# A change to a kernel

A Trainium2 kernel in Tile. Each change is traced through the code before it is run; then its result is given, and at the end why.

## The inputs

From the reference program:

~~~python
D_MODEL = 1024
BATCH = 1
SEQ = 512
DEPTH = 1
DEC_BATCH = 1
DEC_SEQ = 1024
PAST_LEN = 128
N_FOURIER_GROUPS = 4
FOURIER_GROUP_DIM = 128
FOURIER_WIDTH = N_FOURIER_GROUPS * FOURIER_GROUP_DIM
N_RET_HEADS = 8
RET_QK_DIM = 64
RET_V_DIM = 128
RET_QK_WIDTH = N_RET_HEADS * RET_QK_DIM
RET_V_WIDTH = N_RET_HEADS * RET_V_DIM
CHUNK = 128
ROPE_THETA = 10000.0
D_FF = 2816
CONV_WIDTH = 3
NORM_EPS = 1e-6
GN_EPS = 1e-5
IN_SPLITS = [FOURIER_WIDTH, RET_QK_WIDTH, RET_QK_WIDTH, RET_V_WIDTH, RET_V_WIDTH, D_MODEL, D_MODEL]
IN_WIDTH = sum(IN_SPLITS)
kernel_name = "hybrid_fnet_retention_convglu_encoder"
_drawn_inputs = setup_inputs
def setup_inputs(seed: int = 0) -> dict:
    key = jax.random.key(seed)
    ks = jax.random.split(key, 16)
    f32 = jnp.float32
    gamma0 = 1.0 - 2.0 ** (-5.0 - np.arange(N_RET_HEADS, dtype=np.float32))
    logit0 = jnp.asarray(np.log(gamma0 / (1.0 - gamma0)).astype(np.float32))
    decay_logit = logit0[None, None, :] + 0.05 * jax.random.normal(ks[7], (DEPTH, 2, N_RET_HEADS), f32)
    return {
        "x_prompt": jax.random.normal(ks[0], (BATCH, SEQ, D_MODEL), f32),
        "x_sample": jax.random.normal(ks[1], (DEC_BATCH, DEC_SEQ, D_MODEL), f32),
        "norm1_g": 1.0 + 0.02 * jax.random.normal(ks[2], (DEPTH, D_MODEL), f32),
        "w_in": jax.random.normal(ks[3], (DEPTH, D_MODEL, IN_WIDTH), f32) * D_MODEL ** -0.5,
        "w_four_proj": jax.random.normal(ks[4], (DEPTH, FOURIER_WIDTH, D_MODEL), f32) * FOURIER_WIDTH ** -0.5,
        "w_ret_proj": jax.random.normal(ks[5], (DEPTH, RET_V_WIDTH, D_MODEL), f32) * RET_V_WIDTH ** -0.5,
        "w_out": jax.random.normal(ks[6], (DEPTH, D_MODEL, D_MODEL), f32) * D_MODEL ** -0.5,
        "ret_decay_logit": decay_logit,
        "norm2_g": 1.0 + 0.02 * jax.random.normal(ks[8], (DEPTH, D_MODEL), f32),
        "w_up": jax.random.normal(ks[9], (DEPTH, D_MODEL, 2 * D_FF), f32) * D_MODEL ** -0.5,
        "conv_w": jax.random.normal(ks[10], (DEPTH, CONV_WIDTH, D_FF), f32) * CONV_WIDTH ** -0.5,
        "conv_b": 0.01 * jax.random.normal(ks[11], (DEPTH, D_FF), f32),
        "w_down": jax.random.normal(ks[12], (DEPTH, D_FF, D_MODEL), f32) * D_FF ** -0.5,
        "final_norm_g": 1.0 + 0.02 * jax.random.normal(ks[13], (D_MODEL,), f32),
    }
def setup_inputs(seed=0):
    import zlib
    import numpy as np
    out = dict(_drawn_inputs(seed))
    spreads = {}
    factors = {'norm1_g': 3.409, 'norm2_g': 4.077, 'conv_b': 23.395, 'final_norm_g': 7.509}
    for name, (base, spread) in spreads.items():
        noise = np.random.default_rng([zlib.crc32(name.encode()), seed]).standard_normal(out[name].shape)
        drawn = base * np.exp(spread * noise) if base else spread * noise
        out[name] = __import__('jax').numpy.asarray(drawn.astype(out[name].dtype))
    for name, factor in factors.items():
        out[name] = (out[name] * factor).astype(out[name].dtype)
    return out
~~~

## The kernel

This version passes the check below. Parts that the changes do not touch are left out, as marked.

~~~python
from contextlib import ExitStack
import numpy as np
import concourse.bass as bass
from concourse import mybir
F32 = mybir.dt.float32
F32R = mybir.dt.float32r
AF = mybir.ActivationFunctionType
ALU = mybir.AluOpType
PSUM = bass.MemoryType.PSUM
DRAM = bass.MemoryType.DRAM
P = 128
KD = 8
TC = 512
FF = 22
HEADS = 8
EPS = 1e-6
GN_EPS = 1e-5
LOG2E = 1.4426950408889634
SEQS = ((0, 4, 0, 1), (4, 8, 1, 2))
SL_F, SL_GA, SL_GRET, SL_QKV, SL_GB = 0, 4, 12, 20, 36
SL_RP, SL_WO, SL_DL = 44, 52, 60
N_SLABS = 62
DN_GROUPS = ((0, 2), (2, 5), (5, 8), (8, 11))
OPS = ("A11", "S1", "S2", "A12", "S3", "S4", "A22")
C_ID, C_CS, C_POS, C_SEL, C_END = 0, 128, 256, 260, 388
R_A1, R_A2, R_COS, R_SIN, R_END = 0, 128, 256, 512, 1024
V_G1, V_G2, V_GF, V_CW, V_CB, V_DL, V_END = 0, 8, 16, 24, 90, 112, 128
def emit(ctx, tc, x, wsl, wup, wdq, wd0, wfour, tab, cst, rcst, vec, out):
    nc = tc.nc
    const = ctx.enter_context(tc.tile_pool(name="const", bufs=1))
    dram = ctx.enter_context(tc.tile_pool(name="spill", bufs=1, space=DRAM))
    uctx, wctx = ExitStack(), ExitStack()
    upool = uctx.enter_context(tc.tile_pool(name="u", bufs=24))
    psp = ctx.enter_context(tc.tile_pool(name="ps", bufs=8, space=PSUM))
    def bank(cols=512):
        t = psp.tile([P, 512], F32, name="bank", tag="bank")
        return t if cols == 512 else t[:, :cols]
    cs = const.tile([P, C_END], F32, name="cs")
    vc = const.tile([P, V_END], F32, name="vc")
    ones = const.tile([P, 1], F32, name="ones")
    nc.gpsimd.memset(ones, 1.0)
    warm = const.tile([P, 1], F32, name="warm")
    nc.scalar.activation(warm, ones, AF.Identity)
    mhalf = const.tile([P, 8], F32, name="mhalf")
    nc.gpsimd.memset(mhalf, -0.5)
    two = const.tile([P, 1], F32, name="two")
    nc.gpsimd.memset(two, 2.0)
    ident = cs[:, C_ID:C_ID + P]
    nc.sync.dma_start(vc, vec)
    def spill(name):
        return dram.tile([P, TC], F32, name=name, tag=name)
# ... lines 52 to 55 left out
    def utile(kind, dtype=F32R):
        return upool.tile([P, TC], dtype, name=kind, tag=kind)
    def split(h, l, src):
        nc.scalar.copy(h, src)
        nc.vector.tensor_tensor(l, src, h.bitcast(F32), op=ALU.subtract)
    state = {"ww": (1152, 1032)}
    def tmp(name):
        pool, tag, bufs = state["tmp"]
        return pool.tile([P, TC], F32, name=name, tag=tag, bufs=bufs)
    def wtiles():
        wpool = state["w"]
        wide, cols = state["ww"]
        r = wpool.tile([P, wide], F32, name="wr", tag="wr", bufs=2)
        state["turn"] += 1
        pool, n = (state["wx"], 1) if state["wx"] and state["turn"] % 5 == 4 or state["turn"] < 0 else (wpool, 4)
        return (r, *(pool.tile([P, cols], F32R, name=x, tag=x, bufs=n) for x in ("wl", "wh")))
    def slab(src, cols=1024):
        r, l, h = wtiles()
        nc.sync.dma_start(r[:, :cols], src)
        split(h[:, :cols], l[:, :cols], r[:, :cols])
        return h, l
    def slab_piece(src, k, r, hl):
        if r is None:
            r, *lh = wtiles()
            hl = lh[::-1]
        c = slice(k * 256, (k + 1) * 256)
        nc.sync.dma_start(r[:, c], src[:, c])
        split(hl[0][:, c], hl[1][:, c], r[:, c])
        return r, hl
    def wslab(i):
        return slab(wsl[i])
    def mm3(o, lh, ll, rh, rl, first, last, go_on=False):
        nc.tensor.matmul(o, lh, rh, start=first, stop=False, skip_group_check=go_on)
        nc.tensor.matmul(o, ll, rh, start=False, stop=False, skip_group_check=go_on)
        nc.tensor.matmul(o, lh, rl, start=False, stop=last, skip_group_check=go_on)
    def proj_steps(ps, w, act):
        for k in range(KD):
            c = slice(k * P, (k + 1) * P)
            mm3(ps, w[0][:, c], w[1][:, c], act[0][k], act[1][k], k == 0, k == KD - 1)
            if k in (2, 5):
                yield
    def proj(w, act):
        ps = bank()
        for _ in proj_steps(ps, w, act):
            pass
        return ps
    def rstd_cols(acc, n=4):
        ps = bank(n)
        for c in range(n):
            nc.tensor.matmul(ps[:, c:c + 1], acc[:, c * P:(c + 1) * P], ones, start=True, stop=True)
        v = const.tile([P, 4], F32, name="nv", tag="nv", bufs=1)[:, :n]
        r = const.tile([P, 4], F32, name="nr", tag="nr", bufs=9)[:, :n]
        nc.vector.tensor_scalar(v, ps, 1.0 / 1024.0, EPS, op0=ALU.mult, op1=ALU.add)
        nc.gpsimd.tensor_tensor(r, v, mhalf[:, 0:n], op=ALU.pow)
        return r
    def rstd_rows(r, n=4):
        ps = bank()
        for c in range(n):
            nc.tensor.matmul(ps[:, c * P:(c + 1) * P], r[:, c:c + 1].broadcast_to([P, P]), ident,
                             start=True, stop=True)
        return ps
    class SumSq:
        def __init__(self, first=None, pool=False):
            self.acc, self.first, self.pool = None, first, pool
        def add(self, src, pool=False):
            sq = (self.first if self.acc is None and self.first is not None else tmp("sq"))[:, :src.shape[1]]
            if self.pool or pool:
                nc.gpsimd.tensor_tensor(sq, src, src, op=ALU.mult)
            else:
                nc.scalar.activation(sq, src, AF.Square)
            if self.acc is None:
                self.acc = sq
            else:
                (nc.gpsimd if self.pool else nc.vector).tensor_tensor(self.acc, self.acc, sq, op=ALU.add)
    state["w"] = wctx.enter_context(tc.tile_pool(name="w", bufs=4, reuse_waits="tile"))
    bctx = ExitStack()
    rc = bctx.enter_context(tc.tile_pool(name="rc", bufs=1, reuse_waits="tile"))
    state.update(wx=bctx.enter_context(tc.tile_pool(name="wx", bufs=1, reuse_waits="tile")), turn=-1)
    fctx = ExitStack()
    pqp = fctx.enter_context(tc.tile_pool(name="pq", bufs=1, side="right", reuse_waits="tile"))
    f1ctx = ExitStack()
    fp = f1ctx.enter_context(tc.tile_pool(name="f1", bufs=13, side="right", reuse_waits="tile"))
    state["tmp"] = fp, "f2", 13
    u = [None] * 3
    rcol, rrow = [None] * 3, [None] * 3
    class Prep:
        def __init__(self, t):
            self.t = t
            self.ss = SumSq(rc.tile([P, R_END], F32, name="rs", tag="rs")[:, :TC] if t == 0 else None, t == 2)
            self.xs = []
            u[t] = ([], [])
        def fetch(self):
            k = len(self.xs)
            if self.t == 1:
                xs = tmp("xs")
            else:
                xs = pqp.tile([P, 516], F32, name="xs", tag=f"pq1{k // 4}{k // 2 % 2}{'hl'[k % 2]}")[:, :TC]
            nc.sync.dma_start(xs, x[self.t, len(self.xs)])
            self.xs.append(xs)
        def scale(self):
            k = len(u[self.t][0])
            xs = self.xs[k]
            g = vc[:, V_G1 + k:V_G1 + k + 1]
            h, l = utile("uh"), utile("ul")
            nc.scalar.activation(h, xs, AF.Identity, scale=g)
            nc.vector.scalar_tensor_tensor(l, xs, g, h.bitcast(F32), op0=ALU.mult, op1=ALU.subtract)
            u[self.t][0].append(h)
            u[self.t][1].append(l)
        def square(self, k):
            self.ss.add(self.xs[k], self.t == 1 and k % 2 == 1)
            self.xs[k] = None
        def cols(self):
            rcol[self.t] = rstd_cols(self.ss.acc)
        def rows(self):
            ps = rstd_rows(rcol[self.t])
            rrow[self.t] = rc.tile([P, TC], F32, name=f"rrow{self.t}")
            nc.scalar.copy(rrow[self.t], ps)
    def f_slab(pr, kk):
        return wslab(SL_F + 2 * pr + kk)
    def f_mm(ps, g, t, k):
        c = slice((k % 4) * 256 + g % 2 * P, (k % 4) * 256 + (g % 2 + 1) * P)
        w = wf[g // 2][k // 4]
        mm3(ps, w[0][:, c], w[1][:, c], u[t][0][k], u[t][1][k], k == 0, k == KD - 1)
    ft = {}
    def f_evac(t, g, ps):
        ft[t, g] = fp.tile([P, TC], F32, name="ft", tag="f2")
        nc.scalar.copy(ft[t, g], ps)
    def f_proj(t, g):
        ps = bank()
        for k in range(KD):
            f_mm(ps, g, t, k)
        f_evac(t, g, ps)
    pq = {}
    z64 = [[fp.tile([P, n, 4], F32R, name=f"z64{i}{n}", bufs=1) for i in range(2)] for _, n, _, _ in SEQS]
    def channel_dft(si, pr):
        c0, ncs, t0, nt = SEQS[si]
        zt = []
        for c2 in range(ncs // 2):
            ps = bank()
            zh = fp.tile([P, 512], F32R, name="zh", tag="f2")
            zl = fp.tile([P, 512], F32R, name="zl", tag="f2")
            for j in range(2):
                c = 2 * c2 + j
                b = slice(j * 256, (j + 1) * 256)
                o = ps[:, b].rearrange("p (q g j) -> p q g j", q=2, g=2)
                for gi in range(2):
                    src = ft[t0 + c // 4, 2 * pr + gi]
                    nc.tensor.matmul(o[:, :, gi], src[:, (c % 4) * P:(c % 4 + 1) * P],
                                     cs[:, C_CS:C_CS + P], start=True, stop=True)
            for j in range(2):
                c = 2 * c2 + j
                b = slice(j * 256, (j + 1) * 256)
                r = rcol[t0 + c // 4][:, c % 4:c % 4 + 1]
                nc.scalar.activation(zh[:, b], ps[:, b], AF.Identity, scale=r)
                nc.vector.scalar_tensor_tensor(zl[:, b], ps[:, b], r, zh.bitcast(F32)[:, b],
                                               op0=ALU.mult, op1=ALU.subtract)
            for z, zz in ((zh, z64[si][0]), (zl, z64[si][1])):
                nc.vector.tensor_copy(zz[:, 2 * c2:2 * c2 + 2, 2 * pr:2 * pr + 2],
                                      z.bitcast(F32).rearrange("p (c q x) -> p c q x", c=2, q=2)[:, :, 1, 0:128:64])
            zt.append((zh, zl))
        return zt
    def sequence_dft(si, zts):
        c0, ncs, t0, nt = SEQS[si]
        spans = nt
        acc = {pr: [[bank(258) for _ in range(spans)] for _ in range(2)] for pr in zts}
        acc64 = [bank(258) for _ in range(spans)] if 1 in zts else []
        per = 4 // (2 * spans)
        for c in range(ncs):
            if c % per == 0:
                th, tl = slab(tab[si * 2 + c // per], 1032)
            b = (c % 2) * 256
            for pr, zt in zts.items():
                zh, zl = zt[c // 2]
                for q in range(2):
                    for s in range(spans):
                        col = ((c % per) * 2 * spans + q * spans + s) * 258
                        m = slice(b + q * P, b + (q + 1) * P)
                        args = (th[:, col:col + 258], tl[:, col:col + 258], c == 0, c == ncs - 1)
                        mm3(acc[pr][q][s], zh[:, m], zl[:, m], *args)
                        if q == 0 and pr == 1:
                            mm3(acc64[s][0:4], z64[si][0][:, c], z64[si][1][:, c], *args)
            yield
        w = spans * 258
        for pr in zts:
            for q in range(2):
                h, l = (pqp.tile([P, w], F32R, name=f"pq{x}", tag=f"pq{si}{pr}{q}{x}") for x in "hl")
                for s in range(spans):
                    m = slice(s * 258, (s + 1) * 258)
                    split(h[:, m], l[:, m], acc[pr][q][s])
                pq[si, pr, q] = h, l
        if not acc64:
            return
        m64 = fp.tile([P, 516], F32, name="m64", tag="m64", bufs=1)
        n64 = pqp.tile([P, w], F32R, name=f"n64{si}")
        for s in range(spans):
            nc.scalar.copy(m64[0:4, s * 258:(s + 1) * 258], acc64[s][0:4])
        for s in range(spans):
            m = slice(s * 258, (s + 1) * 258)
            ps = bank(258)
            nc.tensor.matmul(ps, cs[0:4, C_SEL:C_SEL + P], m64[0:4, m], start=True, stop=True)
            nc.scalar.copy(n64[:, m], ps)
            nc.vector.tensor_tensor(n64[32:64, m], ps[32:64], n64.bitcast(F32)[32:64, m], op=ALU.subtract)
        pq[si, 64] = n64
    def gate(pool, tag, ps, t, bufs=None):
        sg = pool.tile([P, TC], F32, name="sg", tag=tag, bufs=bufs)
        nc.vector.tensor_tensor(sg, ps, rrow[t], op=ALU.mult)
        nc.scalar.activation(sg, sg, AF.Sigmoid)
        return sg
    def gb_main(ns, pool, tag, bufs=None):
        for n in ns:
            wgb = wslab(SL_GB + n)
            for t in range(3):
                ps = bank()
                for _ in proj_steps(ps, wgb, u[t]):
                    yield
                sg = gate(pool, tag, ps, t, bufs)
                nc.scalar.dma_start(sb_d[n][t], sg)
                yield
    preps = [Prep(t) for t in range(3)]
    wf = [[None] * 2 for _ in range(2)]
    raw = [None] * 2
    for k in range(4):
        preps[0].fetch()
        for pr in range(2):
            raw[pr], wf[pr][0] = slab_piece(wsl[SL_F + 2 * pr], k, raw[pr], wf[pr][0])
        preps[0].scale()
    for kk in range(4):
        preps[0].fetch()
    for pr in range(2):
        wf[pr][1] = f_slab(pr, 1)
    state["turn"] = -N_SLABS
    for k in range(4):
        preps[0].scale()
    for k in range(KD):
        preps[1].fetch()
    nc.sync.dma_start(cs, cst)
    for k in range(KD):
        preps[0].square(k)
    fps = [bank() for _ in range(4)]
    for k in range(KD):
        for g in range(4):
            f_mm(fps[g], g, 0, k)
    preps[0].cols()
    for g in range(4):
        f_evac(0, g, fps[g])
    for k in range(KD):
        preps[1].scale()
        preps[1].square(k)
    def small(name, cols=16):
        return rc.tile([P, cols], F32, name=name)
    dl = vc[:, V_DL:V_DL + 16]
    a = const.tile([P, 16], F32, name="nv", tag="nv", bufs=1)
    e, z, z2, pl = (fp.tile([P, 16], F32, name=n, bufs=1) for n in ("de", "dz", "dz2", "dp"))
    nc.vector.scalar_tensor_tensor(a, dl, -1.0, dl, op0=ALU.mult, op1=ALU.max)
    nc.vector.tensor_scalar(a, a, -LOG2E, None, op0=ALU.mult)
    nc.gpsimd.tensor_tensor(e, two.broadcast_to([P, 16]), a, op=ALU.pow)
    for k in range(KD):
        preps[2].fetch()
    f_proj(1, 0)
    z00 = channel_dft(0, 0)
    f_proj(1, 1)
    z01 = channel_dft(0, 1)
    preps[1].cols()
    for k in range(KD):
        preps[2].scale()
    for i, _ in enumerate(sequence_dft(0, {0: z00, 1: z01})):
        preps[2].square(2 * i)
        preps[2].square(2 * i + 1)
    f_proj(2, 0)
    nc.vector.tensor_scalar(z, e, 2.0, None, op0=ALU.add)
    nc.vector.reciprocal(z2, z)
    nc.vector.tensor_tensor(z, e, z2, op=ALU.mult)
    nc.vector.tensor_tensor(z2, z, z, op=ALU.mult)
    nc.vector.tensor_scalar(pl, z2, 2.0 / 19.0, None, op0=ALU.mult)
    for m in (17, 15, 13, 11, 9, 7, 5, 3):
        nc.vector.scalar_tensor_tensor(pl, pl, 2.0 / m, z2, op0=ALU.add, op1=ALU.mult)
    nc.vector.scalar_tensor_tensor(pl, pl, 2.0, z, op0=ALU.add, op1=ALU.mult)
    nc.vector.tensor_scalar(z, dl, 0.0, None, op0=ALU.min)
    nc.vector.tensor_tensor(z, z, pl, op=ALU.subtract)
    f_proj(2, 1)
    preps[2].cols()
    l2 = const.tile([P, 16], F32, name="nv", tag="nv", bufs=1)
    nc.vector.tensor_scalar(l2, z, LOG2E, None, op0=ALU.mult)
    ex = rc.tile([P, 2, 2, 8], F32, name="ex")
    for which in range(2):
        for d in range(2):
            col = C_POS + 2 * which + d
            nc.vector.tensor_scalar(ex[:, which, d], l2[:, 8 * d:8 * d + 8], cs[:, col:col + 1],
                                    0.0 if which else -3.0, op0=ALU.mult, op1=ALU.add)
    qk_dec = rc.tile([P, 2, 2, 8], F32, name="qk_dec")
    gx = small("gx", 8)
    nc.vector.tensor_scalar(gx[0:64], l2[0:64, 0:8], 128.0, None, op0=ALU.mult)
    nc.vector.tensor_scalar(gx[64:128], l2[64:128, 8:16], 128.0, None, op0=ALU.mult)
    g128 = small("g128", 8)
    nc.gpsimd.tensor_tensor(g128, two.broadcast_to([P, 8]), gx, op=ALU.pow)
    nc.gpsimd.tensor_tensor(qk_dec.rearrange("p a b c -> p (a b c)"), two.broadcast_to([P, 32]),
                            ex.rearrange("p a b c -> p (a b c)"), op=ALU.pow)
    rs = rc.tile([P, R_END], F32, name="rs", tag="rs")
    nc.sync.dma_start(rs, rcst)
    decD, decT = {}, {}
    def decay_d(hp):
        D = rc.tile([P, 2, P], F32, name="D", tag="D", bufs=4)
        for i in range(2):
            h = 2 * hp + i
            nc.vector.tensor_scalar(D[:, i], rs[:, R_A1:R_A1 + P], l2[:, h:h + 1], None, op0=ALU.mult)
            nc.vector.scalar_tensor_tensor(D[:, i], rs[:, R_A2:R_A2 + P], l2[:, 8 + h:9 + h], D[:, i],
                                           op0=ALU.mult, op1=ALU.add)
        D = D.rearrange("p h n -> p (h n)")
        decD[hp] = D
        for q in range(4):
            m = slice(64 * q, 64 * (q + 1))
            nc.gpsimd.tensor_tensor(D[:, m], two.broadcast_to([P, 64]), D[:, m], op=ALU.pow)
    def decay_t(hp):
        TD = rc.tile([P, 2, P], F32, name="TD", tag="TD", bufs=2)
        ps = bank(256)
        for i in range(2):
            h = 2 * hp + i
            nc.vector.tensor_copy(TD[:, i].rearrange("p (d j) -> p d j", d=2),
                                  qk_dec[:, 0, :, h].unsqueeze(2).broadcast_to([P, 2, 64]))
            nc.tensor.transpose(ps[:, i * P:(i + 1) * P], TD[:, i], ident)
        decT[hp] = TD.rearrange("p h n -> p (h n)")
        nc.vector.tensor_copy(decT[hp], ps)
    z10 = channel_dft(1, 0)
    for hp in range(4):
        decay_d(hp)
    todo = [(t, g) for g in (2, 3) for t in (1, 2)]
    for i, _ in enumerate(sequence_dft(1, {0: z10})):
        if i % 2 == 0 and todo:
            f_proj(*todo.pop(0))
    state["turn"] = -1
    for q in preps:
        q.rows()
    z11 = channel_dft(1, 1)
    fill = gb_main(range(1), fp, "f2", 13)
    next(fill)
    for _ in sequence_dft(1, {1: z11}):
        next(fill, None)
    list(fill)
    f1ctx.close()
    f2ctx = ExitStack()
    f2 = f2ctx.enter_context(tc.tile_pool(name="f2", bufs=2, side="right", reuse_waits="tile"))
    for n in range(KD):
        ra, wl, wh = wtiles()
        rb = ra[:, 640:1152]
        nc.sync.dma_start(ra, wfour[n])
        nc.vector.tensor_tensor(ra[:, 0:256], ra[:, 0:256], rb[:, 0:256], op=ALU.add)
        nc.vector.tensor_tensor(ra[:, 256:512], ra[:, 256:512], rb[:, 256:512], op=ALU.subtract)
        split(wh[:, :640], wl[:, :640], ra[:, :640])
        nc.vector.tensor_copy(wh[64:96, 512:640], wl[64:96, 512:640])
        br = f2.tile([P, 3 * TC], F32, name="br", tag="br")
        for si, (c0, ncs, t0, nt) in enumerate(SEQS):
            S = nt * TC
            b = br[:, t0 * TC:t0 * TC + S]
            for s in range(nt):
                m = slice(s * 258, (s + 1) * 258)
                pe, po = bank(258), bank(258)
                for q, ps in ((1, po), (0, pe)):
                    for pr in range(2):
                        c = slice((2 * q + pr) * P, (2 * q + pr + 1) * P)
                        h, l = pq[si, pr, q]
                        mm3(ps, wh[:, c], wl[:, c], h[:, m], l[:, m], pr == 0, q == 1 and pr == 1)
                    if q == 0:
                        nc.tensor.matmul(ps, wh[:, 512:640], pq[si, 64][:, m], start=False, stop=True)
                ob = f2.tile([P, 258], F32, name="ob", tag="ob")
                nc.scalar.copy(ob, po)
                lo = s * 258
                hi = min(lo + 258, S // 2 + 1)
                nc.vector.tensor_tensor(b[:, lo:hi], pe[:, :hi - lo], ob[:, :hi - lo], op=ALU.add)
                rl, rh = max(lo, 1), min(hi, S // 2)
                nc.vector.tensor_tensor(b[:, S - rl:S - rh:-1], pe[:, rl - lo:rh - lo], ob[:, rl - lo:rh - lo],
                                        op=ALU.subtract)
        wga = wslab(SL_GA + n)
        for t in range(3):
            sg = gate(f2, "sga", proj(wga, u[t]), t)
            nc.vector.tensor_tensor(sg, sg, br[:, t * TC:(t + 1) * TC], op=ALU.mult)
            nc.sync.dma_start(ma_d[n][t], sg)
# ... lines 432 to 434 left out
    def drive(main):
        for _ in main:
            for sd in list(sides):
                if next(sd, sides) is sides:
                    sides.remove(sd)
    rctx = ExitStack()
    rp = rctx.enter_context(tc.tile_pool(name="ret", bufs=2, side="right", reuse_waits="tile"))
    qbds = []
    for i in range(2):
        qbd = rp.tile([P, 2, P], F32, name=f"qbd{i}", tag=f"qbd{i}", bufs=1)
        nc.gpsimd.memset(qbd, 0.0)
        qbds.append(qbd)
    turn = [0]
    class Seq:
        def __init__(self, hp, si):
            self.hp, self.si = hp, si
            self.S, self.qd, self.os = {}, {}, {}
            self.st = None
        def s_tile(self, c):
            if c not in self.S:
                self.S[c] = rp.tile([P, 256], F32, name="S", tag="S", bufs=8)
            return self.S[c]
    def ret_chunk(sq, c, ps):
        hp = sq.hp
        c0, ncs, t0, nt = SEQS[sq.si]
        S = sq.S
        pr = rp.tile([P, 512], F32, name="pr", tag="pr")
        nc.scalar.activation(pr, ps, AF.Identity, scale=rcol[t0 + c // 4][:, c % 4:c % 4 + 1])
        v = pr[:, 256:512]
        t1 = rp.tile([P, 4, 2, 32], F32, name="t1", tag="t1")
        t2 = rp.tile([P, 4, 2, 32], F32, name="t2", tag="t2", bufs=1)
        cos = rs[:, R_COS + 32 * c:R_COS + 32 * (c + 1)]
        sin = rs[:, R_SIN + 64 * c:R_SIN + 64 * (c + 1)].rearrange("p (s j) -> p s j", s=2)
        nc.vector.tensor_tensor(t1.rearrange("p a s j -> p (a s) j"),
                                pr[:, 0:256].rearrange("p (a j) -> p a j", j=32),
                                cos.unsqueeze(1).broadcast_to([P, 8, 32]), op=ALU.mult)
        nc.vector.tensor_tensor(t2, pr[:, 0:256].rearrange("p (a s j) -> p a s j", s=2, j=32)[:, :, ::-1, :],
                                sin.unsqueeze(1).broadcast_to([P, 4, 2, 32]), op=ALU.mult)
        r = rp.tile([P, 384], F32, name="r", tag="r")
        t1f, t2f = (q.rearrange("p a s j -> p a (s j)") for q in (t1, t2))
        nc.vector.tensor_tensor(r[:, 0:256].rearrange("p (h d j) -> p h d j", h=2, d=2),
                                t1f[:, 0:2].unsqueeze(2).broadcast_to([P, 2, 2, 64]),
                                t2f[:, 0:2].unsqueeze(2).broadcast_to([P, 2, 2, 64]), op=ALU.add)
        rk = r[:, 256:384].rearrange("p (h j) -> p h j", h=2)
        nc.vector.tensor_tensor(rk, t1f[:, 2:4], t2f[:, 2:4], op=ALU.add)
        kd = rp.tile([P, 2, 2, 64], F32, name="kd", tag="kd")
        nc.gpsimd.tensor_tensor(kd, rk.unsqueeze(2).broadcast_to([P, 2, 2, 64]),
                                qk_dec[:, 1, :, 2 * hp:2 * hp + 2].rearrange("p d h -> p h d")
                                .unsqueeze(3).broadcast_to([P, 2, 2, 64]), op=ALU.mult)
        yield
        yield
        tp = bank(384)
        for i in (2, 0, 1):
            nc.tensor.transpose(tp[:, i * P:(i + 1) * P], r[:, i * P:(i + 1) * P], ident)
        kT = rp.tile([P, P], F32, name="kT", tag="kT")
        nc.scalar.copy(kT, tp[:, 256:384])
        qbd = qbds[turn[0] % 2]
        turn[0] += 1
        nc.scalar.copy(qbd[0:64, 0], tp[0:64, 0:P])
        nc.vector.tensor_copy(qbd[64:128, 1], tp[64:128, P:2 * P])
        qd = sq.qd[c] = rp.tile([P, 256], F32, name="qd", tag="qd", bufs=9)
        nc.vector.tensor_tensor(qd, tp[:, 0:256], decT[hp], op=ALU.mult)
        yield
        sp = bank(256)
        nc.tensor.matmul(sp, kT, qbd.rearrange("p h n -> p (h n)"), start=True, stop=True)
        sT = rp.tile([P, 256], F32, name="sT", tag="sT")
        nc.vector.scalar_tensor_tensor(sT, sp, 0.125, decD[hp], op0=ALU.mult, op1=ALU.mult)
        yield
        kvp = bank()
        for i in range(2):
            m = slice(i * P, (i + 1) * P)
            nc.tensor.matmul(kvp[:, 256 + i * P:256 + (i + 1) * P], kd[:, i].rearrange("p d j -> p (d j)"),
                             v[:, m], start=True, stop=True)
        for i in range(2):
            m = slice(i * P, (i + 1) * P)
            nc.tensor.matmul(kvp[:, m], sT[:, m], v[:, m], start=True, stop=True)
        if c == 0:
            nc.gpsimd.memset(sq.s_tile(0)[0:64], 0.0)
        if c + 1 < ncs:
            nxt = sq.s_tile(c + 1)
            if c == 0:
                nc.scalar.copy(nxt[0:64], kvp[0:64, 256:512])
            else:
                for i in range(2):
                    m = slice(i * P, (i + 1) * P)
                    nc.vector.scalar_tensor_tensor(nxt[0:64, m], S[c][0:64, m],
                                                   g128[0:64, 2 * hp + i:2 * hp + i + 1],
                                                   kvp[0:64, 256 + i * P:256 + (i + 1) * P],
                                                   op0=ALU.mult, op1=ALU.add)
        else:
            nc.gpsimd.memset(S[c][64:128], 0.0)
        if c > 0:
            nc.scalar.copy(S[c - 1][64:128], kvp[64:128, 256:512])
        sq.os[c] = rp.tile([P, 256], F32, name="o", tag="o", bufs=12)
        nc.scalar.copy(sq.os[c], kvp[:, 0:256])
        if c == ncs - 1:
            sides.append(ret_states(sq))
    def ret_states(sq):
        hp = sq.hp
        c0, ncs, t0, nt = SEQS[sq.si]
        S, qd, os = sq.S, sq.qd, sq.os
        for c in range(ncs - 2, 0, -1):
            for i in range(2):
                m = slice(i * P, (i + 1) * P)
                nc.vector.scalar_tensor_tensor(S[c - 1][64:128, m], S[c][64:128, m],
                                               g128[64:128, 2 * hp + i:2 * hp + i + 1],
                                               S[c - 1][64:128, m], op0=ALU.mult, op1=ALU.add)
        yield
        for q in range(nt):
            st = rp.tile([P, 4, 2, 6], F32, name="st", tag="st")
            mv = rp.tile([P, 4, 2, 2], F32, name="mv", tag="mv")
            rr = rp.tile([P, 8], F32, name="rr", tag="rr")
            for j in range(3, -1, -1) if q == 0 and nt == 1 else range(4):
                c = 4 * q + j
                ps = bank(256)
# ... lines 550 to 567 left out
            yield
    def ret_store(sq, q, i, sg):
        t = SEQS[sq.si][2] + q
        ps = bank()
        for j in range(4):
            nc.tensor.transpose(ps[:, j * P:(j + 1) * P], sq.os[4 * q + j][:, i * P:(i + 1) * P], ident)
        nc.vector.tensor_tensor(sg, ps, sg, op=ALU.mult)
        nc.sync.dma_start(og_d[2 * sq.hp + i][t], sg)
    def ret_stores(todo):
        for args in todo:
            ret_store(*args)
            yield
    def ret_main():
        for hp in range(4):
# ... lines 582 to 601 left out
            for t in range(3):
                for i in range(2):
# ... lines 604 to 606 left out
                    g = rp.tile([P, TC], F32, name="g", tag="g")
                    sg = rp.tile([P, TC], F32, name="sg", tag="sg", bufs=4)
# ... lines 609 to 626 left out
    cp = cctx.enter_context(tc.tile_pool(name="mrg", bufs=5, side="right", reuse_waits="tile"))
    def og_split(t):
        gh, gl = [], []
        for k in range(KD):
            o = cp.tile([P, TC], F32, name="og", tag="st")
            l = cp.tile([P, TC], F32R, name="gl", tag="gl", bufs=KD)
            h = cp.tile([P, TC], F32R, name="gh", tag="gh", bufs=KD)
            nc.sync.dma_start(o, og_d[k][t])
            split(h, l, o)
            gh.append(h)
            gl.append(l)
        return gh, gl
# ... lines 639 to 645 left out
    def left(name, bufs=1, stack=ctx):
        return stack.enter_context(tc.tile_pool(name=name, bufs=bufs, reuse_waits="tile"))
    def right(name, bufs, stack):
        return stack.enter_context(tc.tile_pool(name=name, bufs=bufs, side="right", reuse_waits="tile"))
    state["wx"] = None
    rrp = left("rr")
    rr = [rrp.tile([P, TC], F32, name=f"rr{t}") for t in range(3)]
# ... lines 653 to 661 left out
    def optile(home):
        return home.tile([P, TC], F32R, name="op", tag="op")
    def op_split(i, src):
        l, h = optile(homes[i]), optile(homes[i])
        split(h, l, src)
        return h, l
    def norm2(t, ss):
        r = rstd_cols(ss.acc)
        yield
        ps = rstd_rows(r)
        nc.scalar.copy(rr[t], ps)
    uop = {name: [None] * 4 for name in OPS}
    def u_ops(k):
        a = {}
        for row, t in ((1, 1), (2, 2)):
            for c in range(2):
                kk = k + 4 * c
                v = xp.tile([P, TC], F32, name="xs", tag="xs")
# ... lines 680 to 697 left out
    def chain(*gens):
        for g in gens:
            yield from g
            yield
    def w_ops(src, w):
        raw = wp.tile([P, 2048], F32, name="wr", tag="wr", bufs=2)[:, :4 * w]
        nc.sync.dma_start(raw, src)
        b = raw.rearrange("p (b c) -> p b c", b=4)
        def hl(src, n):
            tag, bufs = ("w", 4) if n == 2 else ("w4", 1)
            l = wp.tile([P, n * 512], F32R, name=tag + "l", tag=tag + "l", bufs=bufs)[:, :n * w]
            h = wp.tile([P, n * 512], F32R, name=tag + "h", tag=tag + "h", bufs=bufs)[:, :n * w]
            split(h, l, src)
            return [(h[:, i * w:(i + 1) * w], l[:, i * w:(i + 1) * w]) for i in range(n)]
        b11, b21 = hl(raw[:, :2 * w], 2)
        ta = wp.tile([P, 1024], F32, name="wt", tag="wt", bufs=2)[:, :2 * w]
        nc.vector.tensor_tensor(ta.rearrange("p (b c) -> p b c", b=2), b[:, 2:4], b[:, 0:3:2], op=ALU.subtract)
        t1, t3 = hl(ta, 2)
        tb = wp.tile([P, 1024], F32, name="wt", tag="wt", bufs=2)[:, :2 * w]
# ... lines 717 to 720 left out
        return {"A11": b11, "A12": b21, "S4": b22, "A22": t4, "S1": t1, "S2": t2, "S3": t3}
    def product(ps, w, act, name, start=False):
        n = len(act[name])
        for k, (h, l) in enumerate(act[name]):
            c = slice(k * P, (k + 1) * P)
            wh, wl = w[name]
            mm3(ps, wh[:, c], wl[:, c], h, l, start and k == 0, k == n - 1, not start)
# ... lines 728 to 748 left out
    def tick():
        for it in list(late):
            if next(it, late) is late:
                late.remove(it)
    def quads(jobs):
        prev = None
        for prep, act, cols, sink, after in jobs:
# ... lines 756 to 770 left out
    for it, t in enumerate(order):
        mh, ml = [], []
        for n in range(KD):
            w = wslab(SL_RP + n)
            ps = proj(w, og)
            l = mp.tile([P, TC], F32R, name="ml", tag="ml")
            h = mp.tile([P, TC], F32R, name="mh", tag="mh")
            sb = cp.tile([P, TC], F32, name="sb", tag="st")
            ma = cp.tile([P, TC], F32, name="ma", tag="st")
# ... lines 780 to 796 left out
        ss = SumSq(rr[0] if t == 0 else None)
        for n in range(KD):
            w = wslab(SL_WO + n)
            ps = proj(w, (mh, ml))
            xr = xp.tile([P, TC], F32, name="xs", tag="xs")
# ... lines 802 to 809 left out
    for _ in pend or ():
# ... lines 811 to 813 left out
    for _ in u_ops(3):
        pass
    nctx.close()
    def dspill(name, cols):
        return dram.tile([P, cols], F32, name=name, tag=name)
    opd = []
    for p in range(FF // 2):
        first, second, s12, s34 = dspill(f"da{p}", TC), *(dspill(f"d{x}{p}", 2 * TC) for x in "bcd")
        opd.append({"A11": first, "A12": second[:, :TC], "A22": second[:, TC:], "S1": s12[:, :TC],
                    "S2": s12[:, TC:], "S3": s34[:, :TC], "S4": s34[:, TC:], "tiles": (first, second, s12, s34)})
    def conv_gelu(dp, j, g, n):
        cw = [vc[:, V_CW + 3 * j + i:V_CW + 3 * j + i + 1] for i in range(3)]
        hc = dp.tile([P, n], F32, name="hc", tag="hc")
        nc.scalar.activation(hc, g, AF.Identity, bias=vc[:, V_CB + j:V_CB + j + 1], scale=cw[1])
        nc.vector.scalar_tensor_tensor(hc[:, 1:], g[:, :n - 1], cw[0], hc[:, 1:], op0=ALU.mult, op1=ALU.add)
        nc.vector.scalar_tensor_tensor(hc[:, :n - 1], g[:, 1:], cw[2], hc[:, :n - 1], op0=ALU.mult, op1=ALU.add)
        nc.scalar.activation(hc, hc, AF.Gelu)
        return hc
    def up_job(dp, j, act, half, after):
        g = dp.tile([P, 2 * half], F32, name="g", tag="g", bufs=2)
        v = dp.tile([P, 2 * half], F32, name="v", tag="v")
        lo, hi = slice(0, half), slice(half, 2 * half)
# ... lines 836 to 849 left out
        def done():
            hc = conv_gelu(dp, j, g, 2 * half)
            nc.vector.tensor_tensor(hc, v, hc, op=ALU.mult)
            after(j, hc)
# ... lines 854 to 857 left out
    H = TC // 2
    LO, HI = slice(0, H), slice(H, TC)
    OPS0 = ("one", "s12h", "s12l", "x1h", "x1l", "s34h", "s34l")
    op0_d = [{name: dram.tile([P, TC], F32, name=f"o{name}{k}", tag=f"o{name}{k}") for name in OPS0}
             for k in range(4)]
    def op0_split(k, name, src):
        h, l = (xp0.tile([P, TC], F32R, name="hl", tag="hl", bufs=2) for _ in range(2))
        split(h, l, src)
        nc.sync.dma_start(op0_d[k][name + "h"], h.bitcast(F32))
        nc.sync.dma_start(op0_d[k][name + "l"], l.bitcast(F32))
    def ops0(k):
        xk = []
        for kk in (k, k + 4):
            v = xp0.tile([P, TC], F32, name="xk", tag="xk")
# ... lines 872 to 876 left out
        one = xp0.tile([P, TC], F32R, name="hl", tag="hl", bufs=2)
# ... lines 878 to 882 left out
        s = xp0.tile([P, TC], F32, name="xk", tag="xk")
# ... lines 884 to 894 left out
    def y_load(t, n):
        if (t, n) in early:
            tag = early[t, n]
            ys[t, n] = xp0.tile([P, TC], F32, name="y", tag=tag, bufs=3 if tag == "xk" else 2)
        elif (t, n) not in ys:
            ys[t, n] = yp.tile([P, TC], F32, name="y", tag="y", bufs=9)
        nc.sync.dma_start(ys[t, n], x2_d[n][t])
    held = []
    def spill_pair(j, a):
# ... lines 904 to 908 left out
        d = opd[j // 2]["tiles"]
        lo, hi = slice(0, TC), slice(TC, 2 * TC)
        nc.sync.dma_start(d[0], a0[:, lo])
        nc.sync.dma_start(d[1], a1)
        s12 = tp.tile([P, 2 * TC], F32, name="v", tag="v")
# ... lines 914 to 916 left out
        s34 = tp.tile([P, 2 * TC], F32, name="v", tag="v")
# ... lines 918 to 920 left out
    for j, _ in enumerate(quads([up_job(tp, j, uop, TC, spill_pair) for j in range(FF)])):
# ... lines 922 to 928 left out
    def final(home, t, m, ss, fast):
        pool, tag, bufs = home
        cols = m.stop - m.start
        for _ in range(2):
            yield
        r = rstd_cols(ss.acc, cols // P)
        for _ in range(2):
            yield
        ps = rstd_rows(r, cols // P)
        rw = pool.tile([P, TC], F32, name="fr", tag=tag, bufs=bufs)[:, :cols]
        nc.scalar.copy(rw, ps[:, :cols])
        for n in range(KD):
# ... lines 941 to 946 left out
            if not fast:
                yield
    def y_done(t, n, m, ss):
        y = ys[t, n][:, m]
        ss.add(y)
        nc.scalar.activation(y, y, AF.Identity, scale=vc[:, V_GF + n:V_GF + n + 1])
        if t:
            nc.sync.dma_start(x2_d[n][t], y)
    def final_rows(t, ss):
        for _ in range(2):
            yield
        r = rstd_cols(ss.acc)
        for _ in range(2):
            yield
        nc.scalar.copy(rr[t], rstd_rows(r))
    def final_late(t, n):
        y = opa.tile([P, TC], F32, name="fy", tag="op")
        nc.sync.dma_start(y, x2_d[n][t])
        nc.vector.tensor_tensor(y, y, rr[t], op=ALU.mult)
        nc.sync.dma_start(out[t, n], y)
    def down_job(gi, q, act, sums):
        p0, p1 = DN_GROUPS[gi]
        def sink(what, ps):
# ... lines 970 to 986 left out
    def act_ops(p):
        ops = {}
        for name in OPS:
            l, h = (optile(home) for home in pair_homes[p])
            nc.sync.dma_start(l.bitcast(F32), opd[p][name])
            nc.scalar.copy(h, l.bitcast(F32))
            nc.vector.tensor_tensor(l, l.bitcast(F32), h.bitcast(F32), op=ALU.subtract)
            ops[name] = h, l
        return ops
    uop0 = {name: [None] * 4 for name in OPS}
    def u_ops0():
        def get(k, name):
            o = optile(opa)
            nc.sync.dma_start(o.bitcast(F32), op0_d[k][name])
            return o
# ... lines 1002 to 1009 left out
    def down_jobs():
        sums = None
        for gi, (p0, p1) in enumerate(DN_GROUPS):
            pairs = [act_ops(p) for p in range(p0, p1)]
            act = {name: [o[name] for o in pairs] for name in OPS}
            if gi == len(DN_GROUPS) - 1:
                sums = {t: SumSq(yp.tile([P, TC], F32, name=f"acc{t}")) for t in (1, 2)}
# ... lines 1017 to 1024 left out
    for _ in quads(down_jobs()):
# ... lines 1026 to 1034 left out
    def keep(j, a):
        pool, tag, bufs = ap[0 if j < 11 else 1 if j < 20 else 2]
        l, h = (pool.tile([P, TC], F32R, name=x, tag=tag, bufs=bufs) for x in ("al", "ah"))
        split(h, l, a)
        acts[j] = h, l
    for j, _ in enumerate(quads([up_job(t0p, j, uop0, H, keep) for j in range(FF)])):
# ... lines 1041 to 1045 left out
    for n in range(KD):
        ys[0, n] = opa.tile([P, TC], F32, name="y", tag="op")
        nc.sync.dma_start(ys[0, n], x2_d[n][0])
    for n in range(KD):
        ps = bank()
# ... lines 1051 to 1060 left out
        ss = SumSq()
# ... lines 1062 to 1077 left out
    xs = np.concatenate([np.asarray(inputs["x_prompt"])[0], np.asarray(inputs["x_sample"])[0]], axis=0)
    x = f(xs.reshape(3, TC, KD, P).transpose(0, 2, 3, 1))
    def cols(w, n):
        return w[:, n * P:(n + 1) * P].reshape(KD, P, P).transpose(1, 0, 2).reshape(P, 1024)
# ... lines 1082 to 1088 left out
    for pr in range(2):
# ... lines 1090 to 1105 left out
    for gi, (p0, p1) in enumerate(DN_GROUPS):
        rows = w_dn[2 * P * p0:2 * P * p1].reshape(p1 - p0, 2, P, 2, 4, P)
# ... lines 1108 to 1113 left out
    rows = np.zeros((P, 1152 // P, 1024), np.float32)
    for pr in range(2):
        for gi in range(2):
# ... lines 1117 to 1127 left out
    tab = []
    for S, spans in ((512, 1), (1024, 2)):
# ... lines 1130 to 1133 left out
        per = 2 // spans
        both = both.reshape(S // (P * per), per, P, spans * 516).transpose(0, 2, 1, 3)
        tab.append(both.reshape(-1, P, 1032))
    tab = f(np.concatenate(tab))
# ... lines 1138 to 1165 left out
def kernel(**inputs):
# ... lines 1167 to 1171 left out
    args = [nc.dram_tensor(n, a.shape, F32, kind="ExternalInput").ap() for n, a in arrays]
    out = nc.dram_tensor("out", (3, KD, P, TC), F32, kind="ExternalOutput").ap()
# ... lines 1174 to 1179 left out
~~~

## The check

Each version is built for the chip and then run in the instruction-level simulator with its race detector on. The run must end, and the outputs must be finite and agree with the reference within bounds. A version can fail by a data race, a semaphore race, a deadlock, NaN or inf, wrong values, a read of memory that it has not written, or a refusal by the build. The simulator fills memory that was never written with NaN and refuses most reads of bytes that still belong to an earlier tile. Tile gives a tile its slot at its first write; tiles of one tag take their slots in the order in which the code first writes them, while other ready work may be reordered; a deadlock over slots is found when the kernel is built. The race detector takes semaphore waits and drains, with what follows from them, as order. Queue order serves between TensorE's matmuls and transposes, except in the row-tile case below; on another engine it does not order a compute instruction's write after an earlier compute instruction's read, whatever the distance. It also counts as data races, when nothing orders them, two engines on one PSUM bank and 32-partition quadrant, reads included; two matmuls from different row tiles of one tiling mode into one bank and quadrant; and two Pool instructions in which different Q7 cores both read or both write the same 16 partitions, the cores being counted from each operand's start partition. A wait on an engine's compute instruction covers its earlier compute instructions. Most reads of SBUF or PSUM bytes last written under another tensor's name are refused, padding included.

## Change 1, to the kernel above

~~~diff
--- before.py
+++ after.py
@@ -69,10 +69,10 @@
         state["turn"] += 1
         pool, n = (state["wx"], 1) if state["wx"] and state["turn"] % 5 == 4 or state["turn"] < 0 else (wpool, 4)
         return (r, *(pool.tile([P, cols], F32R, name=x, tag=x, bufs=n) for x in ("wl", "wh")))
-    def slab(src, cols=1024):
+    def slab(src, cols=1024, rows=P):
         r, l, h = wtiles()
-        nc.sync.dma_start(r[:, :cols], src)
-        split(h[:, :cols], l[:, :cols], r[:, :cols])
+        nc.sync.dma_start(r[:rows, :cols], src)
+        split(h[:rows, :cols], l[:rows, :cols], r[:rows, :cols])
         return h, l
     def slab_piece(src, k, r, hl):
         if r is None:
@@ -177,42 +177,58 @@
         w = wf[g // 2][k // 4]
         mm3(ps, w[0][:, c], w[1][:, c], u[t][0][k], u[t][1][k], k == 0, k == KD - 1)
     ft = {}
+    fx = [[fp.tile([P, 1], F32, name=f"fx{si}{g}", bufs=1) for g in range(4)] for si in range(2)]
     def f_evac(t, g, ps):
-        ft[t, g] = fp.tile([P, TC], F32, name="ft", tag="f2")
-        nc.scalar.copy(ft[t, g], ps)
+        f = ft[t, g] = fp.tile([P, TC], F32, name="ft", tag="f2")
+        r = rrow[t]
+        lo = (TC // 2, TC, 0)[t]
+        if lo:
+            nc.vector.tensor_tensor(f[:, :lo], ps[:, :lo], r[:, :lo], op=ALU.mult)
+        if lo < TC:
+            nc.vector.tensor_tensor(f[:, lo + 1:], ps[:, TC - 1:lo:-1], r[:, TC - 1:lo:-1], op=ALU.mult)
+            nc.vector.tensor_tensor(fx[min(t, 1)][g], ps[:, lo:lo + 1], r[:, lo:lo + 1], op=ALU.mult)
+            nc.gpsimd.memset(f[:, lo:lo + 1], 0.0)
     def f_proj(t, g):
         ps = bank()
         for k in range(KD):
             f_mm(ps, g, t, k)
         f_evac(t, g, ps)
+    cr = fp.tile([P, P], F32, name="cr", bufs=1)
     pq = {}
-    z64 = [[fp.tile([P, n, 4], F32R, name=f"z64{i}{n}", bufs=1) for i in range(2)] for _, n, _, _ in SEQS]
+    z64 = [[fp.tile([P, n // 2 + 1, 4], F32R, name=f"z64{i}{n}", bufs=1) for i in range(2)] for _, n, _, _ in SEQS]
     def channel_dft(si, pr):
         c0, ncs, t0, nt = SEQS[si]
+        half = ncs // 2
         zt = []
-        for c2 in range(ncs // 2):
+        for c2 in range(half // 2):
             ps = bank()
             zh = fp.tile([P, 512], F32R, name="zh", tag="f2")
             zl = fp.tile([P, 512], F32R, name="zl", tag="f2")
             for j in range(2):
                 c = 2 * c2 + j
-                b = slice(j * 256, (j + 1) * 256)
-                o = ps[:, b].rearrange("p (q g j) -> p q g j", q=2, g=2)
+                o = ps[:, j * 256:(j + 1) * 256].rearrange("p (q g j) -> p q g j", q=2, g=2)
                 for gi in range(2):
-                    src = ft[t0 + c // 4, 2 * pr + gi]
-                    nc.tensor.matmul(o[:, :, gi], src[:, (c % 4) * P:(c % 4 + 1) * P],
-                                     cs[:, C_CS:C_CS + P], start=True, stop=True)
-            for j in range(2):
-                c = 2 * c2 + j
-                b = slice(j * 256, (j + 1) * 256)
-                r = rcol[t0 + c // 4][:, c % 4:c % 4 + 1]
-                nc.scalar.activation(zh[:, b], ps[:, b], AF.Identity, scale=r)
-                nc.vector.scalar_tensor_tensor(zl[:, b], ps[:, b], r, zh.bitcast(F32)[:, b],
-                                               op0=ALU.mult, op1=ALU.subtract)
+                    g = 2 * pr + gi
+                    up = ft[t0 + nt - 1, g][:, (nt == 1) * 256:]
+                    m = slice(c * P, (c + 1) * P)
+                    nc.tensor.matmul(o[:, :, gi], ft[t0, g][:, m], cs[:, C_CS:C_CS + P], start=True, stop=False)
+                    nc.tensor.matmul(o[:, :, gi], up[:, m], cr, start=False, stop=True)
+            split(zh, zl, ps)
             for z, zz in ((zh, z64[si][0]), (zl, z64[si][1])):
                 nc.vector.tensor_copy(zz[:, 2 * c2:2 * c2 + 2, 2 * pr:2 * pr + 2],
                                       z.bitcast(F32).rearrange("p (c q x) -> p c q x", c=2, q=2)[:, :, 1, 0:128:64])
             zt.append((zh, zl))
+        ps = bank(256)
+        zx = fp.tile([P, TC], F32R, name="zx", tag="f2")
+        zh, zl = zx[0:1, 0:256], zx[0:1, 256:512]
+        o = ps[0:1].rearrange("p (q g j) -> p q g j", q=2, g=2)
+        for gi in range(2):
+            nc.tensor.matmul(o[:, :, gi], fx[si][2 * pr + gi], cs[:, C_CS:C_CS + P], start=True, stop=True)
+        split(zh, zl, ps[0:1])
+        for z, zz in ((zh, z64[si][0]), (zl, z64[si][1])):
+            nc.vector.tensor_copy(zz[0:1, half, 2 * pr:2 * pr + 2],
+                                  z.bitcast(F32).rearrange("p (q x) -> p q x", q=2)[:, 1, 0:128:64])
+        zt.append((zh, zl))
         return zt
     def sequence_dft(si, zts):
         c0, ncs, t0, nt = SEQS[si]
@@ -220,7 +236,9 @@
         acc = {pr: [[bank(258) for _ in range(spans)] for _ in range(2)] for pr in zts}
         acc64 = [bank(258) for _ in range(spans)] if 1 in zts else []
         per = 4 // (2 * spans)
-        for c in range(ncs):
+        half = ncs // 2
+        mid = slab(tab[si * 2 + half // per, 0:1, 0:spans * 258], spans * 258, 1)
+        for c in range(half):
             if c % per == 0:
                 th, tl = slab(tab[si * 2 + c // per], 1032)
             b = (c % 2) * 256
@@ -230,10 +248,17 @@
                     for s in range(spans):
                         col = ((c % per) * 2 * spans + q * spans + s) * 258
                         m = slice(b + q * P, b + (q + 1) * P)
-                        args = (th[:, col:col + 258], tl[:, col:col + 258], c == 0, c == ncs - 1)
+                        args = (th[:, col:col + 258], tl[:, col:col + 258], c == 0, c == half - 1)
                         mm3(acc[pr][q][s], zh[:, m], zl[:, m], *args)
                         if q == 0 and pr == 1:
                             mm3(acc64[s][0:4], z64[si][0][:, c], z64[si][1][:, c], *args)
+            for pr, zt in zts.items() if c == 0 else ():
+                zh, zl = zt[-1]
+                for s in range(spans):
+                    args = *(m[0:1, s * 258:(s + 1) * 258] for m in mid), False, False
+                    mm3(acc[pr][0][s], zh[:, 0:P], zl[:, 0:P], *args)
+                    if pr == 1:
+                        mm3(acc64[s][0:4], z64[si][0][0:1, half], z64[si][1][0:1, half], *args)
             yield
         w = spans * 258
         for pr in zts:
@@ -289,6 +314,8 @@
     for k in range(KD):
         preps[1].fetch()
     nc.sync.dma_start(cs, cst)
+    nc.gpsimd.tensor_copy(cr[:, :65], cs[:, C_CS:C_CS + 65])
+    nc.gpsimd.tensor_scalar(cr[:, 65:], cs[:, C_CS + 65:C_CS + P], -1.0, None, op0=ALU.mult)
     for k in range(KD):
         preps[0].square(k)
     fps = [bank() for _ in range(4)]
@@ -296,11 +323,14 @@
         for g in range(4):
             f_mm(fps[g], g, 0, k)
     preps[0].cols()
+    preps[0].rows()
     for g in range(4):
         f_evac(0, g, fps[g])
     for k in range(KD):
         preps[1].scale()
         preps[1].square(k)
+    preps[1].cols()
+    preps[1].rows()
     def small(name, cols=16):
         return rc.tile([P, cols], F32, name=name)
     dl = vc[:, V_DL:V_DL + 16]
@@ -315,12 +345,13 @@
     z00 = channel_dft(0, 0)
     f_proj(1, 1)
     z01 = channel_dft(0, 1)
-    preps[1].cols()
     for k in range(KD):
         preps[2].scale()
-    for i, _ in enumerate(sequence_dft(0, {0: z00, 1: z01})):
-        preps[2].square(2 * i)
-        preps[2].square(2 * i + 1)
+        preps[2].square(k)
+    preps[2].cols()
+    preps[2].rows()
+    for _ in sequence_dft(0, {0: z00, 1: z01}):
+        pass
     f_proj(2, 0)
     nc.vector.tensor_scalar(z, e, 2.0, None, op0=ALU.add)
     nc.vector.reciprocal(z2, z)
@@ -333,7 +364,6 @@
     nc.vector.tensor_scalar(z, dl, 0.0, None, op0=ALU.min)
     nc.vector.tensor_tensor(z, z, pl, op=ALU.subtract)
     f_proj(2, 1)
-    preps[2].cols()
     l2 = const.tile([P, 16], F32, name="nv", tag="nv", bufs=1)
     nc.vector.tensor_scalar(l2, z, LOG2E, None, op0=ALU.mult)
     ex = rc.tile([P, 2, 2, 8], F32, name="ex")
@@ -380,11 +410,8 @@
         decay_d(hp)
     todo = [(t, g) for g in (2, 3) for t in (1, 2)]
     for i, _ in enumerate(sequence_dft(1, {0: z10})):
-        if i % 2 == 0 and todo:
-            f_proj(*todo.pop(0))
+        f_proj(*todo.pop(0))
     state["turn"] = -1
-    for q in preps:
-        q.rows()
     z11 = channel_dft(1, 1)
     fill = gb_main(range(1), fp, "f2", 13)
     next(fill)
~~~

### Trace

1. The diff, in order.
   - `slab` gains `rows`: DMA and split touch `[:rows, :cols]` of `wr`, `wl`, `wh`.
   - New `fx` tiles (8 of [128,1]). `f_evac` scales by `rrow[t]`, reverses the upper half and zeroes one column.
   - New `cr` [128,128]; `z64` shrinks to `n // 2 + 1`.
   - `channel_dft` loops `half // 2` times, adds two matmuls per group and one `zx` tile (tag `f2`).
   - `sequence_dft` takes a `mid` slab before its loop, loops `half` trips, and uses `mid` in an extra block at `c == 0`.
   - The main body fills `cr` on GpSimd, moves `cols()`/`rows()` earlier, and runs `f_proj(*todo.pop(0))` on every trip.

2. `f_evac` indices. For t=0, lo=256: `f[:, :256]` takes tokens 0..255, and `f[:, 257:]` (255 columns) takes `ps[:, 511:256:-1]`, tokens 511..257, also 255. So `f[256+n]` is x[512-n], `f[256]` is 0, and `fx[0][g]` is x[256]. For t=1, lo=512: the whole tile, no reversal. For t=2, lo=0: `f[:, 1:]` takes tokens 511..1 of the third tile, that is x[1024-n], and `fx[1][g]` is x[512]. Every column is written before use. Each vector instruction has one PSUM input and one SBUF input, and the memset writes SBUF, so the operands are legal. The indices agree with the fold.

3. Is `rrow[t]` ready? `preps[0].cols()` then `.rows()` precede `f_evac(0, g, ...)`; preps 1 and 2 run theirs before `f_proj(1, 0)` and `f_proj(2, 0)`. `ident` comes from `cs`, whose DMA is written before them. PSUM: 4 `fps` banks plus two more make 6 of 8. This closes.

4. Are the sign columns of `cr` right? Columns 0..64 are copied and 65..127 negated. The z64 copy picks column 0 of each q=1 block, the cosine at 64, and columns 65..127 are then sines, odd under the fold. The host lines that build `cst` are left out; the split at 65 fits the `z64` handling. GpSimd reads and writes only SBUF here, under Tile's semaphores.

5. `channel_dft` accumulation. For each `gi`, `start=True, stop=False` with `ft[t0, g]`, then `start=False, stop=True` with `up`. The second group's start clears the whole bank's bits, but the first group has finished, and the Trainium skill on PSUM says only bits are cleared, not data. For si=0, `up` is `ft[0, g][:, 256:]` and c is 0 and 1; for si=1 it is `ft[2, g]` and c is 0..3. The middle group writes `ps[0:1]`, and only `ps[0:1]` is read. Correct.

6. `f2` slots (13). After the fetches 8 `xs` are live, then 4 `ft`, then the accumulator: 13. The next `sq` takes the slot of an `xs` already scaled and squared. Before `sequence_dft(0)` there are 2 `ft` and two sets of zh, zl, zx: 8, plus accumulator and one `sq`. Before `sequence_dft(1, {0: z10})` ends: 5 z tiles and 4 `ft`. No overrun.

7. Space. `fx` at 32 bytes is 256, `cr` 512, and `z64` with 32-byte padding falls from 384 to 320: growth 704 bytes. Printed tiles at this point, old: u 98304, w 9216+33024, wx 8256, pq 28224, f2 26624, m64 2080, decay 256, z64 384, rc 16704, const 2560, which sum to 225632. The new sum is 226336 against 229376 active bytes. It exceeds the 208 KiB left after descriptor scratch, but so does the passing sum, so that carveout evidently does not bind this build. 3040 bytes remain under the active size.

8. The `mid` table. `tab[si * 2 + half // per, 0:1, 0:spans * 258]`: si=0 has per=2, half=2, index 1; si=1 has per=1, half=4, index 6, of 10 entries. Row 0 there is token S/2, and its first columns are the q=0 cosine spans. The sine at S/2 is zero, so leaving out q=1 is right. The values close.

9. Where do `mid` and `th` live? `wtiles` chooses
   `pool, n = (state["wx"], 1) if state["wx"] and state["turn"] % 5 == 4 or state["turn"] < 0 else (wpool, 4)`.
   `and` binds before `or`, so a negative turn alone selects `wx` with one buffer per tag. The turn starts at -1; the four F slabs run at turns 0, 1, 2, 3 and take all four `wl`/`wh` slots of `wpool`. Then `state["turn"] = -N_SLABS`, -62. No `wtiles` call follows until `sequence_dft(0, ...)`, since `f_proj` reuses `wf` and `channel_dft` loads no slab. There `mid = slab(...)` makes the turn -61 and takes `wx` `wl` and `wh`, bufs=1. At c=0, `0 % 2 == 0`, so `th, tl = slab(...)` makes the turn -60 and asks for the same two single slots.

10. Can `mid` be released before `th` is written? Its last readers are in `for pr, zt in zts.items() if c == 0 else ():`, namely `mm3(acc[pr][0][s], ..., *args)` and the `acc64` ones, with first=False. They come after the c=0 main `mm3`, which has first = `c == 0` True, reads `th`/`tl` and opens the same accumulators.
    - `split` into the new `h` and `l` waits for the release of `mid`.
    - That release waits for the `mid` matmuls.
    - Those follow the c=0 matmuls into the same banks, a write after write on PSUM as well as queue order on TensorE.
    - The c=0 matmuls wait for the `split` into `h` and `l`.
    The circle is closed. `wr` with two buffers does not help, because `wl` and `wh` are the blocked tags. Does the smaller row count matter? `mid` fills one row, but a slot belongs to the whole tile.

11. Might `th` be first written ahead of `mid`? Tiles of one tag are first written in code order, and `mid` comes first. The reverse would not free it either, since c=1 still reads `th` after the `mid` matmuls.

12. The rest. `sequence_dft(1, {0: z10})` runs with the turn still negative, and hits the same circle. The last call, after `state["turn"] = -1`, has `wpool` to use. Four trips match four `todo` entries. In that last call 6 accumulators and one fill bank make 7, as before.

13. Ranking. The arithmetic of the fold, the slots of `f2` and the PSUM banks hold. The single-buffer `wx` circle in `sequence_dft(0)` exists on every schedule and is met when slots are assigned at build time, before any value is computed. The forecast is a deadlock over the `wl`/`wh` slots.

Verdict before the run: it deadlocks (chance of passing: 3 in 100).

### Result

The version deadlocked.

~~~text
DeadlockException: Deadlock detected!
Tile wh_748 (needed by I-750, InstTensorCopy from kernel.py::59) is waiting for a slot of tag 'wh' (without tag= or offset=, a tile's tag is its name) of pool 'wx' (bufs=1); all of that tag's slots are held by wh_742.
Tile wr_988 (needed by I-991, InstDMACopy from kernel.py::74) is waiting for a slot of tag 'wr' (without tag= or offset=, a tile's tag is its name) of pool 'w' (bufs=2); all of that tag's slots are held by wr_746, wr_982.
Tile TD_4829 (needed by I-4831, InstTensorCopy from kernel.py::403) is waiting for a slot of tag 'TD' (without tag= or offset=, a tile's tag is its name) of pool 'rc' (bufs=2); all of that tag's slots are held by TD_2782, TD_3685.
If the tiles on a line above must be live at the same time, raise bufs= for their tag or give some of them another tag.
  line 1201, in kernel: with _tile.TileContext(nc) as tc, ExitStack() as ctx:
~~~

## Trying a fix

Steps 9 and 10 found this circle: wh_742 is the `mid` slab, and wh_748 is the first table slab, blocked on the one `wh` slot of `wx`. The `wr` and `TD` lines queue behind it. The `mid` products must open the accumulators before `th` is loaded.

~~~diff
--- before.py
+++ after.py
@@ -239,4 +239,11 @@
         half = ncs // 2
         mid = slab(tab[si * 2 + half // per, 0:1, 0:spans * 258], spans * 258, 1)
+        for pr, zt in zts.items():
+            zh, zl = zt[-1]
+            for s in range(spans):
+                args = *(m[0:1, s * 258:(s + 1) * 258] for m in mid), True, False
+                mm3(acc[pr][0][s], zh[:, 0:P], zl[:, 0:P], *args)
+                if pr == 1:
+                    mm3(acc64[s][0:4], z64[si][0][0:1, half], z64[si][1][0:1, half], *args)
         for c in range(half):
             if c % per == 0:
@@ -249,15 +256,8 @@
                         col = ((c % per) * 2 * spans + q * spans + s) * 258
                         m = slice(b + q * P, b + (q + 1) * P)
-                        args = (th[:, col:col + 258], tl[:, col:col + 258], c == 0, c == half - 1)
+                        args = (th[:, col:col + 258], tl[:, col:col + 258], c == 0 and q == 1, c == half - 1)
                         mm3(acc[pr][q][s], zh[:, m], zl[:, m], *args)
                         if q == 0 and pr == 1:
                             mm3(acc64[s][0:4], z64[si][0][:, c], z64[si][1][:, c], *args)
-            for pr, zt in zts.items() if c == 0 else ():
-                zh, zl = zt[-1]
-                for s in range(spans):
-                    args = *(m[0:1, s * 258:(s + 1) * 258] for m in mid), False, False
-                    mm3(acc[pr][0][s], zh[:, 0:P], zl[:, 0:P], *args)
-                    if pr == 1:
-                        mm3(acc64[s][0:4], z64[si][0][0:1, half], z64[si][1][0:1, half], *args)
             yield
         w = spans * 258
~~~

The last reader of `mid` now precedes the first write of `th`, so one `wx` slot serves both in turn, in all three calls. The q=0 and `acc64` banks are opened by `mid`, the q=1 banks by c=0; no tile or bank is added. The risks are what the deadlock hid: the mix of one-row and full-row matmuls in a bank, and values that rest on left-out host lines. A pass is likely. Chance of passing: 77 in 100.

The patched version passed the check.

The run bears out the cause and the reordered accumulation, values included, though the patched version was not run on a chip. The patch cures the fault and keeps the whole change. "one `wx` slot serves both in turn, in all three calls" is false of the third: there `mid`, at turn 1, comes from `w`. The first two calls give up splitting `th` before the `mid` products end. Tiles of another tag for `mid` would also break the circle, but a new pair of 516 columns, padded to 2080 bytes each, is more than the 3040 bytes that step 7 counts as left.

## Why change 1 failed

A tile holds its slot until its last reader is done, so with one slot per tag that reader must not depend on the next tile of the tag. The rule comes from `bufs=n` with n=1 in `wtiles` and from the wait that the message states. Before the change the same pool was safe: each table slab's matmuls needed no later slab, so they could end and free its slot for the next one.

On a chip. The build stops while the instructions are being ordered, so no program exists and nothing reaches a chip.

The trace in hindsight. Steps 9 to 11 decided it, and they hold: turns -61 and -60 both select `wx`, and the c=0 `mm3` had to precede the `mid` matmuls.

Step 4 and step 8 rest on left-out host lines for `cst` and `tab`, and step 7's remark that the carveout does not bind is an inference. The patched version keeps the fold, the split at 65, the table indices and the new tiles, and it was built and gave values within bounds. So the deadlock hid no second fault there that the check can find.

The message does not show step 12's second circle, in the call for `z10`: `wr_988` waits for a `wr` slot, which the first circle alone explains. The same patched lines serve that call.

To carry over. When a change keeps one slab alive across a loop that loads further slabs, evaluate the pool choice at that call's actual turn value and count the slots of `wl` and `wh`, not only of `wr`. Then check whether the held tile's last reader depends on the tile waiting for its slot.
